# Two-layer encoder trunk with gated attention and Winograd-form feed-forward products

A Trainium2 kernel in Tile, and a series of changes to it. Each change is traced through the code, then its result is given.

The kernel runs `DEPTH` encoder layers over 1280 tokens held feature-major in groups of 512, 512 and 256. Products run on TensorE as high and low float32r halves, and raw weight tiles are loaded, summed by `presum` where the seven-product form needs it, and split by `W.ensure`. In the feed-forward part, `hop` holds the split token operands ("a", "c", "b", "d" and sample tiles), and sixteen `Up` objects multiply them into PSUM tiles that ScalarE and VectorE copy and add into raw outputs. Most 4 KiB tiles share the 48 slots of `spool` under tag "s", and each takes its slot at its first write. The framework tracks accesses to each tile and generates the semaphores, while `tc.manual_schedule()` is in force.

## The inputs

The reference program's inputs, by name, type and shape:

~~~text
x_prompt: float32 [1, 1024, 1024]
x_sample: float32 [1, 256, 1024]
attn_norm_g: float32 [2, 1024]
w_in: float32 [2, 1024, 3840]
q_norm_g: float32 [2, 64]
k_norm_g: float32 [2, 64]
sg_norm_g: float32 [2, 512]
sg_w: float32 [2, 8, 128, 128]
sg_b: float32 [2, 8, 128]
w_branch_a: float32 [2, 512, 1024]
w_branch_b: float32 [2, 512, 1024]
w_mix_out: float32 [2, 1024, 1024]
ffn_norm_g: float32 [2, 1024]
w_up: float32 [2, 1024, 4096]
conv_w: float32 [2, 3, 4096]
conv_b: float32 [2, 4096]
w_down: float32 [2, 2048, 1024]
final_norm_g: float32 [1024]
~~~

## The kernel

This version passes the check below. Parts that the changes do not touch are left out, as marked.

~~~python
import math
from contextlib import ExitStack
import numpy as np
import concourse.bass as bass
import concourse.tile as tile
from concourse import mybir
from concourse._compat import with_exitstack
from concourse.masks import make_identity
F32 = mybir.dt.float32
F32R = mybir.dt.float32r
AF = mybir.ActivationFunctionType
ALU = mybir.AluOpType
AX = mybir.AxisListType
P = 128
D = 1024
S_P, S_S = 1024, 256
NT = S_P + S_S
DEPTH = 2
TILE_ORDER = "mmmmmmAmm2A1t"
LAST_ORDER = "mmmmmmmAm21tAAu3AAv"
DFF = 2048
HD = 64
NH = 8
GRID_W = 64
EPS = 1e-6
GO = (0, 512, 1024)
GN = (512, 512, 256)
GORDER = (2, 0, 1)
NTILE = NT // P
TILES_PER_LAYER = 94
MIX_TILES = 46
SPLITS_PER_LAYER = MIX_TILES + 22 * 4 + 4
CQ, CK, CV, CU, CVS, CGA, CGB = 0, 512, 640, 768, 1280, 1792, 2816
C_ATT, C_FFN, C_FIN, C_SG, C_CW, C_CB = 0, 16, 32, 40, 48, 48 + 192
NCV = 48 + 192 + 64
class FM:
    def __init__(self, alloc, nk, dt, name):
        self.nk, self.dt, self.name, self.alloc = nk, dt, name, alloc
        self.slots = [None, None, None]
    def per(self, g):
        return min(self.nk, 2 if g < 2 else 4)
    def make(self, g):
# ... lines 43 to 48 left out
        return self
    def slot(self, g, i):
        return self.slots[g][i]
    def ch(self, g, k):
        per = self.per(g)
        return self.slots[g][k // per][:, k % per, :]
    def tok(self, t, k):
        g = min(t // 4, 2)
        o = t * P - GO[g]
        return self.ch(g, k)[:, o : o + P]
class FMR:
    def __init__(self, hi, lo, per=2):
        self.h, self.l, self.per, self.n = hi, lo, per, per * len(hi)
    def hi(self, k):
        return self.h[k // self.per][:, k % self.per]
    def lo(self, k):
        return self.l[k // self.per][:, k % self.per]
class SOp:
    def __init__(self, alloc, np, name):
        self.alloc, self.np, self.name = alloc, np, name
        self.a, self.b, self.c, self.d = ([None] * np for _ in range(4))
        self.s = None
    def pair(self, x, i):
        t = getattr(self, x)
        t[i] = [self.alloc([P, 2, 512], F32R, f"{self.name}{x}{j}{i}") for j in "hl"]
        return t[i]
    def b22(self, i):
        self.d[i] = self.alloc([P, 2, 512], F32R, f"{self.name}d{i}")
        return self.d[i]
    def sample(self):
        n = self.np // 2
        self.s = [[self.alloc([P, 4, 256], F32R, f"{self.name}s{j}{i}") for i in range(n)] for j in "hl"]
        return self.s
# ... lines 82 to 87 left out
    def smp(self, k):
        return self.s[0][k // 4][:, k % 4], self.s[1][k // 4][:, k % 4]
LEFT = {"A11": (0, 0), "A21": (0, 1), "A12": (1, 0), "A22": (1, 1), "S2": (2, 0), "S3": (2, 1), "S4": (3, 0), "S1": (3, 1)}
@with_exitstack
def encoder_trunk(ctx, tc, xT, wts, sgw, sgb, cvec, qkg, rope, yT):
    nc = tc.nc
    ctx.enter_context(tc.manual_schedule())
    cpool = ctx.enter_context(tc.tile_pool(name="cpool", bufs=1))
    spool = ctx.enter_context(tc.tile_pool(name="spool", bufs=48))
    tpool = ctx.enter_context(tc.tile_pool(name="tpool", bufs=5))
    smpool = ctx.enter_context(tc.tile_pool(name="smpool", bufs=4))
    dpool = ctx.enter_context(tc.tile_pool(name="dpool", bufs=1, space=bass.MemoryType.DRAM))
    psum = []
    def psum_layout(doubles):
        while psum:
            psum.pop().release()
        if doubles is None:
            return
        for n, bufs in (("p2", doubles), ("p1", 8 - 2 * doubles)):
            if bufs:
                psum.append(
                    tc.alloc_tile_pool(name=n, bufs=bufs, space=bass.MemoryType.PSUM, reuse_waits="tile")
                )
    psum_layout(2)
    def salloc(shape, dt, name):
        return spool.tile(shape, dt, name=name, tag="s")
    def talloc(shape, dt, name):
        return tpool.tile(shape, dt, name=name, tag="t")
    def two():
        return psum[0].tile([P, S_P], F32, name="two", tag="two")
    def one():
        return psum[-1].tile([P, 512], F32, name="one", tag="one")
    ident = cpool.tile([P, P], F32, name="ident")
    make_identity(nc, ident)
    ones_r = cpool.tile([P, P], F32R, name="ones_r")
    ones = ones_r.bitcast(F32)
    nc.vector.memset(ones, 1.0)
    warm = cpool.tile([P, 1], F32, name="warm")
    nc.scalar.activation(out=warm, in_=ones[:, 0:1], func=AF.Identity)
    nhalf = cpool.tile([P, 16], F32, name="nhalf")
    nc.vector.memset(nhalf, -0.5)
    cv = cpool.tile([P, NCV], F32, name="cv")
# ... lines 130 to 138 left out
    class Weights:
# ... lines 140 to 146 left out
        def fetch(self, upto):
            while self.nst < min(upto, DEPTH * TILES_PER_LAYER):
                for _ in self.fetch_parts(1):
                    pass
        def fetch_parts(self, parts):
            i = self.nst
            t = spool.tile([P, 1024], F32, name=f"st{i}", tag="s")
# ... lines 154 to 156 left out
            for j in range(parts):
                c = slice(j * n, (j + 1) * n)
                nc.sync.dma_start(out=t[:, c], in_=wts[i][:, c])
                yield
        def presum(self, eng=None):
            kind, r = plan[self.nsp]
            if kind != "c" or self.summed == r:
                return
            self.summed = r
            eng = eng or nc.gpsimd
            ta, tb = self.st[r], self.st[r + 1]
            a11, a21, a12, a22 = ta[:, :512], ta[:, 512:], tb[:, :512], tb[:, 512:]
            eng.tensor_tensor(out=a22, in0=a21, in1=a22, op=ALU.add)
            eng.tensor_tensor(out=a21, in0=a11, in1=a21, op=ALU.subtract)
            eng.tensor_tensor(out=a11, in0=a22, in1=a11, op=ALU.subtract)
            eng.tensor_tensor(out=a12, in0=a12, in1=a11, op=ALU.subtract)
        def split(self, engs, parts=1):
# ... lines 174 to 182 left out
            hi = spool.tile([P, 1024], F32R, name=f"wh{i}", tag="s")
            lo = spool.tile([P, 1024], F32R, name=f"wl{i}", tag="s")
# ... lines 185 to 187 left out
            for j in range(parts):
# ... lines 189 to 195 left out
                yield
        def ensure(self, upto, engs=None):
            while self.nsp < min(upto, len(plan)):
                for _ in self.split(engs or (nc.gpsimd,)):
                    pass
        def __getitem__(self, i):
            return self.hl[i]
    W = Weights()
    both = (nc.vector, nc.gpsimd)
    def wk(i, j, n):
        hi, lo = W[i]
        return hi[:, j * n : (j + 1) * n], lo[:, j * n : (j + 1) * n]
    def mm3(out, whi, wlo, mhi, mlo, start, stop, more=False):
        nc.tensor.matmul(out=out, lhsT=whi, rhs=mhi, start=start, stop=False, skip_group_check=more)
        nc.tensor.matmul(out=out, lhsT=whi, rhs=mlo, start=False, stop=False, skip_group_check=more)
        nc.tensor.matmul(out=out, lhsT=wlo, rhs=mhi, start=False, stop=stop, skip_group_check=more)
    def split_hi(out, in_):
        nc.scalar.copy(out=out, in_=in_)
    def split_lo(out, in_, hi, eng):
        eng.tensor_tensor(out=out, in0=in_, in1=hi.bitcast(F32), op=ALU.subtract)
    def rsqrt_small(dst, src, n):
        nc.gpsimd.tensor_tensor(out=dst, in0=src, in1=nhalf[:, :n], op=ALU.pow)
    deferred = []
    def pop_deferred():
        if deferred:
            deferred.pop(0)()
    def flush_deferred():
        while deferred:
            deferred.pop(0)()
    rstd_t = cpool.tile([P, 16], F32, name="rstd_t")
    class Norm:
        def __init__(self, x, gcol, hhi, hlo):
            self.x, self.gcol, self.hhi, self.hlo = x, gcol, hhi, hlo
            self.acc, self.diag = {}, {}
            self.rb = None
        def parts(self, g, k):
# ... lines 232 to 239 left out
            )
        def squares(self, g, i, eng=None, later=False):
            n = GN[g]
            eng = eng or nc.gpsimd
            sq = talloc([P, 2, n], F32, f"sq{i}")
            if g < 2:
                src = self.x.slot(g, i)
            else:
                src = self.x.slot(2, i // 2)[:, 2 * (i % 2) : 2 * (i % 2) + 2, :]
            nc.scalar.activation(out=sq, in_=src, func=AF.Square)
            if i == 0:
                self.acc[g] = sq
            def add():
                acc = self.acc[g]
                if i > 0:
                    eng.tensor_tensor(out=acc, in0=acc, in1=sq, op=ALU.add)
                if i == 3:
                    eng.tensor_tensor(out=acc[:, 0], in0=acc[:, 0], in1=acc[:, 1], op=ALU.add)
            if later:
                return add
            add()
        def pair(self, g, i):
            if self.hhi is not None:
                self.parts(g, 2 * i)
                self.parts(g, 2 * i + 1)
            self.squares(g, i)
        def stat(self, g):
            n = GN[g]
            nt = n // P
            acc = self.acc.pop(g)
            ps = one()[:, :n]
            nc.tensor.matmul(out=ps, lhsT=ones, rhs=acc[:, 0], start=True, stop=True)
            own = acc[:, 1].rearrange("p (t n) -> p t n", n=P)
            nc.vector.tensor_tensor(
                out=own, in0=ps.rearrange("p (t n) -> p t n", n=P),
                in1=ident.unsqueeze(1).to_broadcast([P, nt, P]), op=ALU.mult,
            )
            v = smpool.tile([P, 4], F32, name="nv", tag="nv")[:, :nt]
            nc.vector.tensor_reduce(out=v, in_=own, axis=AX.X, op=ALU.add)
            nc.vector.tensor_scalar(
                out=v, in0=v, scalar1=1.0 / D, scalar2=EPS, op0=ALU.mult, op1=ALU.add
            )
            rsqrt_small(rstd_t[:, 4 * g : 4 * g + nt], v, nt)
        def spread(self, g):
            nt = GN[g] // P
            r = rstd_t[:, 4 * g : 4 * g + nt]
            r2 = smpool.tile([P, 2, 4], F32R, name="r2", tag="r2")
            nc.vector.tensor_copy(out=r2[:, 0, :nt], in_=r)
            nc.vector.tensor_tensor(
                out=r2[:, 1, :nt], in0=r, in1=r2[:, 0, :nt].bitcast(F32), op=ALU.subtract
            )
            self.diag[g] = d = talloc([P, 2, nt, P], F32R, "diag")
            for j in range(2):
                nc.vector.tensor_tensor(
                    out=d[:, j], in0=ident.unsqueeze(1).to_broadcast([P, nt, P]),
                    in1=r2[:, j, :nt].bitcast(F32).unsqueeze(2).to_broadcast([P, nt, P]), op=ALU.mult,
                )
        def bcast(self, g):
            n = GN[g]
            ps = one()[:, :n]
            d = self.diag.pop(g)
            for j in range(2):
                nc.tensor.matmul(
                    out=ps, lhsT=ones_r, rhs=d[:, j].rearrange("p a b -> p (a b)"),
                    start=(j == 0), stop=(j == 1),
                )
            if self.rb is None:
                self.rb = talloc([P, NT], F32, "rstd_b")
            nc.scalar.copy(out=self.rb[:, GO[g] : GO[g] + n], in_=ps)
# ... lines 309 to 336 left out
    def times(out, ps, in1):
# ... lines 338 to 342 left out
        ]
    def run(fs):
        for f in fs:
            f()
    def token_rows(ps, t, wi, per, n):
        for k in range(8):
            token_k(ps, t, k, wi, per, n)
            yield k
    def token_k(ps, t, k, wi, per, n):
        whi, wlo = wk(wi + k // per, k % per, n)
        nc.tensor.matmul(out=ps, lhsT=hhi.tok(t, k), rhs=whi, start=(k == 0), stop=False)
        nc.tensor.matmul(out=ps, lhsT=hhi.tok(t, k), rhs=wlo, start=False, stop=False)
        nc.tensor.matmul(out=ps, lhsT=hlo.tok(t, k), rhs=whi, start=False, stop=(k == 7))
    def move_x(src, dst, xx, g, load, only=None):
        per = xx.per(g)
        for i in range(8 // per) if only is None else (only,):
            d = (src if load else dst)[i * per * P : (i + 1) * per * P, GO[g] : GO[g] + GN[g]].rearrange(
                "(c p) n -> p c n", p=P
            )
            if load:
                nc.sync.dma_start(out=xx.slot(g, i), in_=d)
            else:
                nc.sync.dma_start(out=d, in_=xx.slot(g, i))
# ... lines 366 to 393 left out
    for l in range(DEPTH):
# ... lines 395 to 397 left out
        else:
            xs_dram = dpool.tile([D, NT], F32, name="xspill")
# ... lines 400 to 402 left out
        sgw_t = spool.tile([P, 1024], F32, name="sgw_t", tag="s")
        nc.sync.dma_start(out=sgw_t, in_=sgw[l])
        sgb_t = spool.tile([P, 4, P], F32, name="sgb_t", tag="s")
# ... lines 406 to 414 left out
        def vs_post(t):
# ... lines 416 to 420 left out
            ss = smpool.tile([P, 1], F32, name="vss", tag="vss")
            nc.scalar.activation(out=sq, in_=dst, func=AF.Square, accum_out=ss)
            v = smpool.tile([P, 1], F32, name="vv", tag="vv")
# ... lines 424 to 426 left out
            r = smpool.tile([P, 1], F32, name="vr", tag="vr")
# ... lines 428 to 530 left out
        for c in range(8):
            gbi = base + 3 * (c // 2) + (0 if c % 2 == 0 else 2)
            wbi = base + 3 * (c // 2) + 1
            ps = feature_chunk(lambda k: wk(gbi, k, P), hhi, hlo, 8)
            if c % 2 == 0:
                W.ensure(gbi + 4)
            sg = talloc([P, NT], F32, "sgb")
            run(times(sg, ps, norm.rb))
            nc.scalar.activation(out=sg, in_=sg, func=AF.Sigmoid)
            ps = feature_chunk(lambda k: wk(wbi, (c % 2) * 4 + k, P), ushi, uslo, 4)
            if c % 2 == 1:
                W.ensure(gbi + 4)
            run(times(sg, ps, sg))
            d = dpool.tile([P, NT], F32, name=f"tbd{l}_{c}")
            nc.sync.dma_start(out=d, in_=sg)
# ... lines 546 to 548 left out
        for i in range(2):
            r = spool.tile([P, 2, 8, HD], F32, name=f"rope{i}", tag="s")
# ... lines 551 to 561 left out
        for c in range(8):
            ps = feature_chunk(lambda k: wk(base + c, k, P), hhi, hlo, 8)
            W.ensure(base + c + 4)
            sg = talloc([P, NT], F32, "sga")
            run(times(sg, ps, norm.rb))
            nc.scalar.activation(out=sg, in_=sg, func=AF.Sigmoid)
            d = dpool.tile([P, NT], F32, name=f"gad{l}_{c}")
            nc.sync.dma_start(out=d, in_=sg)
            ga_d.append(d)
        def rope1(src, nh, i, t, tmp):
# ... lines 572 to 575 left out
            ss = smpool.tile([P, 8], F32, name="qss", tag="qss")
            r = smpool.tile([P, 8], F32, name="qr", tag="qr")
# ... lines 578 to 589 left out
            rsqrt_small(r[:, :nh], ss[:, :nh], nh)
            nc.gpsimd.tensor_scalar(
                out=r[:, :nh], in0=r[:, :nh], scalar1=rx, scalar2=1.0, op0=ALU.mult, op1=ALU.mult
            )
# ... lines 594 to 602 left out
        def rope2(ts, r, nh):
            t1, sq = ts
            nc.gpsimd.tensor_tensor(out=t1, in0=t1, in1=sq, op=ALU.add)
            t3 = t1.rearrange("p (h d) -> p h d", d=HD)
            nc.gpsimd.tensor_tensor(
                out=t3, in0=t3, in1=r.unsqueeze(2).to_broadcast([P, nh, HD]), op=ALU.mult
            )
            return t3
# ... lines 611 to 625 left out
            def __init__(self, t):
                self.t = t
            def mm(self):
                self.ps = one()
                for _ in token_rows(self.ps, self.t, qi, 2, 512):
                    yield
            def s1(self):
                tmp = talloc([P, 1280], F32, "rt")
                self.t3, self.r = rope1(self.ps, NH, 0, self.t, tmp)
            def s2(self):
                self.t3 = rope2(self.t3, self.r, NH)
# ... lines 637 to 655 left out
            def __init__(self, t):
                self.t = t
            def mm(self):
                self.ps = one()
                for _ in token_rows(self.ps[:, :256], self.t, kvi, 4, 256):
                    pass
# ... lines 662 to 681 left out
            def s2(self):
                self.t3 = rope2(self.t3, self.r, 2)
# ... lines 684 to 700 left out
        class Unit:
# ... lines 702 to 707 left out
            def scores(self, a):
# ... lines 709 to 717 left out
                m = smpool.tile([P, 1], F32, name="mx", tag="mx")
# ... lines 719 to 722 left out
            def expo(self, a):
# ... lines 724 to 729 left out
                s = smpool.tile([P, 1], F32, name="sm", tag="sm")
# ... lines 731 to 735 left out
            def scale(self, a):
                r = smpool.tile([P, 1], F32, name="rs", tag="rs")
                nc.vector.reciprocal(out=r, in_=self.s[a])
                p = self.p[a][:, : self.nk]
                nc.gpsimd.tensor_scalar(
                    out=p, in0=p, scalar1=r, scalar2=1.0, op0=ALU.mult, op1=ALU.mult
                )
            def transposes(self, a):
                nb = self.nk // P
                if self.pT is None and self.t >= 8:
                    pt = talloc([P, 2, 2, 256], F32R, "pTs")
                    self.pT = [[pt[:, 0], pt[:, 1]]]
                elif self.pT is None:
                    self.pT = []
                    for b in range(0, nb, 4):
# ... lines 751 to 754 left out
                for b in range(0, nb, 4):
# ... lines 756 to 761 left out
                    hi = self.pT[b // 4][0][:, :, a * P : (a + 1) * P]
                    lo = self.pT[b // 4][1][:, :, a * P : (a + 1) * P]
                    nc.scalar.copy(out=hi, in_=ps[:, :n])
                    nc.vector.tensor_tensor(
                        out=lo, in0=ps[:, :n], in1=hi.bitcast(F32), op=ALU.subtract
                    )
            def pv(self, part):
# ... lines 769 to 771 left out
                for b in range(nb * part // 2, nb * (part + 1) // 2):
                    kt = b if self.t < 8 else 8 + b
                    lhsT = vG[kt // 4][:, kt % 4, self.kv]
                    for j in range(2):
                        nc.tensor.matmul(
                            out=self.po, lhsT=lhsT, rhs=self.pT[b // 4][j][:, b % 4],
                            start=(b == 0 and j == 0), stop=(b == nb - 1 and j == 1),
                        )
            def out1(self):
                ps = self.po
                self.ot = ot = smpool.tile([P, 2, P], F32, name="ot", tag="ot", bufs=2)
# ... lines 783 to 791 left out
            def out3(self):
# ... lines 793 to 797 left out
                nc.scalar.copy(out=hi, in_=ot[:, 1])
                nc.gpsimd.tensor_tensor(
                    out=olo.tok(self.t, self.hp), in0=ot[:, 1], in1=hi.bitcast(F32), op=ALU.subtract
                )
# ... lines 802 to 804 left out
        def stage(f, n):
            if n < nh:
                u, a = heads[n]
                f(u, a)
        def attention_step(n):
# ... lines 810 to 818 left out
            if n % 2 == 1:
                stage(Unit.scale, n + 1)
            if n >= 6 and n % 2 == 0:
                heads[n - 6][0].out3()
            if n >= 3:
                heads[n - 3][0].pv(1 - n % 2)
            if n >= 5 and n % 2 == 1:
                heads[n - 5][0].out2()
            if n >= 4 and n % 2 == 0:
                heads[n - 4][0].out1()
            stage(Unit.transposes, n)
            stage(Unit.expo, n + 2)
        W.ensure(qi + 2)
        jobs = [KVTile(t) for t in torder] + [QTile(t) for t in torder]
        n = NTILE
        for i, job in enumerate(jobs[:n]):
# ... lines 835 to 839 left out
            job.s1()
        W.ensure(qi + 4, both)
        mm = first_queries(jobs[n], jobs[n + 1])
        next(mm)
        jobs[n - 2].tr()
        jobs[n - 1].s2()
        next(mm)
        jobs[n].s1()
        next(mm)
        jobs[n - 1].tr()
        jobs[n].s2()
# ... lines 851 to 853 left out
        def do(c, i):
            nonlocal step
            if c == "m":
                if i not in mms:
                    mms[i] = jobs[i].mm()
                next(mms[i])
            elif c in "tu":
                jobs[i - 2].tr()
            elif c == "v":
                jobs[i - 1].tr()
            elif c in "23":
                jobs[i - 1].s2()
            elif c == "1":
                jobs[i].s1()
            elif i >= n + 3:
                attention_step(step)
                step += 1
# ... lines 871 to 878 left out
        for n in range(step, nh):
            attention_step(n)
            if 24 <= n < 40:
                if n % 4 == 0:
                    prep = W.split((nc.gpsimd,), 4)
                next(prep)
        units[-3].out3()
        u = units[-2]
# ... lines 887 to 913 left out
        def put(op, k, buf):
            for g in range(3):
                src = buf[:, GO[g] : GO[g] + GN[g]]
                split_hi(op[g].hi(k), src)
                split_lo(op[g].lo(k), src, op[g].hi(k), nc.gpsimd)
        def merge(c, tile_i, op, k, later, mid=None):
            ps = (two(), one())
            for g in (2, 0, 1):
                if g == 1 and mid is not None:
                    mid()
                feature_group(ps, g, lambda k: wk(tile_i, (c % 2) * 4 + k, P), ohi, olo, 4)
            a, b = gates.pop(c)
            def fin():
                put(op, k, a)
                if c + 2 < 8:
                    load_gates(c + 2)
            fs = times(a, ps, a) + [
                lambda: nc.gpsimd.tensor_tensor(out=a, in0=a, in1=b, op=ALU.add),
                fin,
            ]
            if later:
                deferred.extend(fs)
            else:
                run(fs)
        def accumulate(op, g, oc, wblock, xx):
            ps = one()[:, : GN[g]]
            n = op[g].n
            for k in range(n):
                whi, wlo = wblock(oc, k)
                mm3(ps, whi, wlo, op[g].hi(k), op[g].lo(k), k == 0, k == n - 1)
            dst = xx.ch(g, oc)
            nc.vector.tensor_tensor(out=dst, in0=dst, in1=ps, op=ALU.add)
            pop_deferred()
        def round_mid(op, tile_i, xx):
            wblock = lambda oc, k: wk(tile_i + oc // 4, (oc % 4) * 2 + k, P)
            for oc in range(8):
                for g in range(3):
                    accumulate(op, g, oc, wblock, xx)
                if oc % 4 == 3:
                    W.ensure(tile_i + oc // 4 + 4)
            flush_deferred()
        def round_last(op, tile_i, xx, nm, final=False, hook=None, order=None):
            n = op[0].n
            per = 8 // n
            wblock = lambda oc, k: wk(tile_i + oc // per, (oc % per) * n + k, P)
            W.ensure(tile_i + n)
            order = order or ((0, 1, 2) if final else GORDER)
            eng = nc.vector if final else nc.gpsimd
            add = None
            for gi, g in enumerate(order):
                p = order[gi - 1] if gi else None
                for oc in range(8):
                    accumulate(op, g, oc, wblock, xx)
                    if add is not None:
                        add()
                        add = None
                    if hook is not None:
                        hook(gi, g, oc)
                        continue
                    if final and gi and oc == 2:
                        nm.stat(p)
                        nm.spread(p)
                    if final and gi and oc == 3 + gi:
                        nm.bcast(p)
                        deferred.extend(nm.finish(p, yT))
                    if not final and gi == 1 and oc == 4:
                        nm.stat(p)
                    if oc % 2 == 1:
                        if nm.hhi is not None:
                            nm.parts(g, oc - 1)
                            nm.parts(g, oc)
                        if final:
                            add = nm.squares(g, oc // 2, eng, True)
                        elif gi > 0:
                            nm.squares(g, oc // 2, eng)
                    if not final and gi == 0 and oc == 7:
                        for i in range(4):
                            nm.squares(g, i, eng)
                    if not final and gi == 2 and oc == 1:
                        nm.spread(order[0])
                    if gi == 2 and oc % per == per - 1:
                        W.ensure(tile_i + 4 + oc // per + 1, (nc.vector,))
            if final:
                add()
                pop_deferred()
                nm.stat(2)
                flush_deferred()
                nm.spread(2)
                nm.bcast(2)
                run(nm.finish(2, yT))
            flush_deferred()
        load_gates(0)
# ... lines 1006 to 1013 left out
        merge(1, wi, m0, 1, False)
        W.ensure(wi + 4)
        m1 = operand(2, "m1")
        merge(2, wi + 1, m1, 0, False)
        merge(3, wi + 1, m1, 1, True)
        W.ensure(wi + 5)
        round_mid(m0, wi + 2, x)
        m0 = None
        m2 = operand(4, "m2")
        for c in range(4, 8):
            merge(c, wi + 4 + (c - 4) // 2, m2, c - 4, c == 7)
            if c % 2 == 1:
                W.ensure(wi + 8 + (c - 4) // 2)
        round_mid(m1, wi + 6, x)
        kG = vG = qT = m1 = None
        norm = Norm(x, C_FFN + 8 * l, None, None)
        hop = SOp(salloc, 4, "h")
        xs2 = dpool.tile([D, NT], F32, name="xmid")
        def hnorm(g, k):
            xk = x.ch(g, k)
            nc.vector.scalar_tensor_tensor(
                out=xk, in0=xk, scalar=cv[:, norm.gcol + k : norm.gcol + k + 1],
                in1=norm.rb[:, GO[g] : GO[g] + GN[g]], op0=ALU.mult, op1=ALU.mult,
            )
        def split2(t, src, eng):
            split_hi(t[0], src)
            split_lo(t[1], src, t[0], eng)
        def h_sample(i):
            for k in range(4 * i, 4 * i + 4):
                hnorm(2, k)
            if i == 0:
                hop.sample()
            split2((hop.s[0][i], hop.s[1][i]), x.slot(2, i), nc.gpsimd)
        def h_pair(g, i):
            for k in (2 * i, 2 * i + 1):
                hnorm(g, k)
        def split_both(t, src):
            split_hi(t[0], src)
            return [
                lambda j=j, e=e: split_lo(t[1][:, j], src[:, j], t[0][:, j], e)
                for j, e in ((0, nc.vector), (1, nc.gpsimd))
            ]
        def b22(o, i, op, eng):
            d = op.b22(i)
            split_hi(d[:, 0], o[:, 1])
            split_lo(d[:, 1], o[:, 1], d[:, 0], eng)
        def sums_first(e, o, eng):
            eng.tensor_tensor(out=e[:, 0], in0=o[:, 0], in1=e[:, 0], op=ALU.subtract)
            eng.tensor_tensor(out=o[:, 0], in0=o[:, 1], in1=o[:, 0], op=ALU.subtract)
            eng.tensor_tensor(out=o[:, 1], in0=o[:, 1], in1=e[:, 0], op=ALU.subtract)
        def sum_t4(e, o, eng):
            eng.tensor_tensor(out=e[:, 1], in0=e[:, 1], in1=o[:, 1], op=ALU.subtract)
        def h_hook(gi, g, oc):
            i = oc // 2
            if oc % 2 == 1 and not (g == 2 and oc % 4 == 1):
                move_x(None, xs2, x, g, False, only=i if g < 2 else oc // 4)
            if oc % 2 == 1:
                norm.squares(g, i, nc.gpsimd if gi == 2 and oc < 4 else nc.vector)
            if gi == 0:
                if oc % 2 == 1:
                    W.ensure(wi + 13 + i)
            elif gi == 1:
                if oc == 2:
                    norm.stat(1)
                elif oc == 3:
                    norm.spread(1)
                    W.presum()
                elif oc == 5:
                    norm.bcast(1)
                    W.ensure(wi + 17)
                elif oc > 5:
                    h_pair(1, oc - 6)
            else:
                if oc == 0:
                    norm.stat(2)
                    h_pair(1, 2)
                elif oc == 1:
                    norm.spread(2)
                    h_pair(1, 3)
                elif oc == 2:
                    norm.bcast(2)
                    h_sample(0)
                elif oc == 3:
                    h_sample(1)
                elif oc < 6:
                    for q in (2 * oc - 8, 2 * oc - 7):
                        b22(x.slot(1, q), q, hop, nc.gpsimd)
                    if oc == 5:
                        W.ensure(wi + 18)
        W.ahead = 4
        round_last(m2, wi + 8, x, norm, hook=h_hook, order=(1, 2, 0))
        wi += 12
        m2 = ohi = olo = None
        class Product:
            def __init__(self, v, b0, op):
                self.v, self.b0, self.op = v, b0, op
                self.x = self.y = self.z = self.s = None
            def w(self, what, i):
                t, half = LEFT[what]
                hi, lo = W[self.v[t]]
                o = half * 512 + (self.b0 + i) * P
                return hi[:, o : o + P], lo[:, o : o + P]
            def mm(self, out, left, right, more=False):
                for i in range(self.op.np):
                    whi, wlo = self.w(left, i)
                    bhi, blo = self.op.get(right, i)
                    mm3(out, whi, wlo, bhi, blo, not more and i == 0, i == self.op.np - 1, more)
            def first(self):
                self.x, self.y = one(), one()
                for i in range(self.op.np):
                    for out, left, right in ((self.x, "A11", "B11"), (self.y, "A12", "B21")):
                        mm3(out, *self.w(left, i), *self.op.get(right, i), i == 0, i == self.op.np - 1)
            def direct_steps(self):
                self.s = one()
                n = 2 * self.op.np
                for m, ws in enumerate((("A11", "A12"), ("A21", "A22"))):
                    out = self.s[:, 256 * m : 256 * m + 256]
                    for k in range(n):
                        mm3(out, *self.w(ws[k % 2], k // 2), *self.op.smp(k), k == 0, k == n - 1)
                        if k % (n // 2) == n // 2 - 1:
                            yield
            def direct(self):
                for _ in self.direct_steps():
                    pass
            def p6(self):
                self.mm(self.x, "S2", "T2", True)
            def p5(self):
                self.z = one()
                self.mm(self.z, "S1", "T1")
            def p7(self):
                self.mm(self.x, "S3", "T3", True)
            def p4(self):
                self.mm(self.y, "A22", "T4")
            def p3(self):
                self.mm(self.z, "S4", "B22", True)
        final = l == DEPTH - 1
        actd = dpool.tile([DFF, NT], F32, name="actd")
        class Up:
            def __init__(self, j, v):
                self.j, self.p = j, Product(v, 0, hop)
                self.raw = [None, None]
                self.raw_s = None
                self.dst = [None, None]
                self.tap = [None, None]
# ... lines 1158 to 1165 left out
            def part(self, m, half):
                return self.alloc_raw(m)[:, 512 * half : 512 * half + 512]
            def snap(self, m, half):
                nc.scalar.copy(out=self.part(m, half), in_=self.p.x)
            def add(self, m, half, ps, src=None):
                o = self.part(m, half)
                nc.vector.tensor_tensor(out=o, in0=o if src is None else src, in1=ps, op=ALU.add)
            def sample(self):
                if self.raw_s is None:
                    self.raw_s = salloc([P, 2, S_S], F32, "raw_s")
                nc.scalar.copy(out=self.raw_s, in_=self.p.s.rearrange("p (m n) -> p m n", n=S_S))
            def c22(self):
                self.snap(1, 0)
                self.add(1, 1, self.p.z, self.part(1, 0))
            def c21(self):
                self.add(1, 0, self.p.y)
            def c12(self):
                self.add(0, 1, self.p.z)
            def conv(self, m):
                c = self.j + 16 * m
                c0 = C_CW + l * 96 + c
                w0, w1, w2 = (cv[:, c0 + 32 * i : c0 + 32 * i + 1] for i in range(3))
                bias = cv[:, C_CB + l * 32 + c : C_CB + l * 32 + c + 1]
                d = self.dst[m] = talloc([P, NT], F32, "conv")
                r, rs = self.raw[m], self.raw_s[:, m]
                nc.scalar.activation(out=d[:, :S_P], in_=r, func=AF.Identity, scale=w1, bias=bias)
                nc.scalar.activation(out=d[:, S_P:], in_=rs, func=AF.Identity, scale=w1, bias=bias)
                self.tap[m] = (w0, w2)
# ... lines 1194 to 1203 left out
            def gelu(self):
                nc.scalar.activation(out=self.dst[0], in_=self.dst[0], func=AF.Gelu_apprx_tanh)
# ... lines 1206 to 1210 left out
        class Round:
            def __init__(self, r, alloc):
                self.r, self.alloc = r, alloc
                self.op = SOp(salloc, 2, f"a{r}")
            def load(self):
# ... lines 1216 to 1223 left out
                nc.sync.dma_start(out=self.sm, in_=actd[rows, S_P:].rearrange("(c p) n -> p c n", p=P))
            def sample(self):
                s = self.op.sample()
                split2((s[0][0], s[1][0]), self.sm, nc.vector)
            def a(self, i):
                split2(self.op.pair("a", i), self.e[i], nc.vector)
            def sums(self, i):
                b22(self.o[i], i, self.op, nc.vector)
                sums_first(self.e[i], self.o[i], nc.vector)
                sum_t4(self.e[i], self.o[i], nc.vector)
            def b(self, i):
                split2(self.op.pair("b", i), self.e[i], nc.vector)
            def c(self, i):
                split2(self.op.pair("c", i), self.o[i], nc.vector)
            def direct(self):
                n = f"a{self.r}"
                g = [[[None] * 2, [None] * 2] for _ in range(2)]
                def step(h, i):
                    t = [salloc([P, 2, 512], F32R, f"{n}{j}{h}{i}") for j in "hl"]
                    g[h][0][i], g[h][1][i] = t
                    split2(t, (self.e, self.o)[h][i], nc.vector)
                self.sample()
                for h in range(2):
                    for i in range(2):
                        step(h, i)
                return [FMR(*g[0]), FMR(*g[1]), FMR(self.op.s[0], self.op.s[1], 4)]
        v0 = wi
        psum_layout(0)
        def group_tiles(j):
            return [v0 + i for i in ((0, 1, 4, 5), (2, 3, 6, 7))[j]] if j < 2 else [v0 + 4 * j + i for i in range(4)]
        ups = [Up(j, group_tiles(j)) for j in range(2)]
        d0, d1 = (u.p.direct_steps() for u in ups)
        next(d0)
        next(d0)
        norm.stat(0)
        next(d0)
        next(d0)
        norm.spread(0)
        next(d1)
        norm.bcast(0)
        for _ in d1:
            pass
        los = []
        for i in range(4):
            h_pair(0, i)
            run(los)
            los = split_both(hop.pair("a", i), x.slot(0, i))
        run(los)
        for u in ups:
            u.p.first()
        los = []
        for i in range(4):
            sums_first(x.slot(0, i), x.slot(1, i), nc.vector)
            sum_t4(x.slot(0, i), x.slot(1, i), nc.gpsimd)
            run(los)
            los = split_both(hop.pair("c", i), x.slot(1, i))[::-1]
            if i == 2:
                ups[0].snap(0, 0)
        run(los)
        for i in range(4):
            e = x.slot(0, i)
            h, lo = hop.pair("b", i)
            for j, eng in ((0, nc.vector), (1, nc.gpsimd)):
                split_hi(h[:, j], e[:, j])
                split_lo(lo[:, j], e[:, j], h[:, j], eng)
        for u in ups:
            u.sample()
        ups[1].snap(0, 0)
        W.presum(nc.vector)
        W.ensure(v0 + 7)
        x = None
        for u in ups:
            u.add(0, 0, u.p.y)
        prev = None
        rounds = [Round(r, salloc if r == 0 else talloc) for r in range(4)]
        for j in range(16):
            v = v0 + 4 * j
            if j < 2:
                u = ups[j]
            else:
                u = Up(j, group_tiles(j))
                u.p.first()
                u.p.direct()
            if j == 1:
                u.p.p6()
                u.snap(0, 1)
            if j > 0:
                prev.conv(0)
                prev.conv(1)
                if j > 1:
                    u.snap(0, 0)
                    W.ensure(v + 4)
                prev.taps(0)
                prev.gelu()
                if j > 1:
                    u.add(0, 0, u.p.y)
                prev.taps(1)
                prev.act()
                if j > 1:
                    u.sample()
                W.ensure(v + 5)
            if j == 15:
                rounds[0].load()
                for i in range(2):
                    rounds[0].a(i)
                rounds[0].sample()
            if j != 1:
                u.p.p6()
                u.snap(0, 1)
            u.p.p5()
            u.p.p7()
            u.c22()
            W.ensure(v + (8 if j == 0 else 6))
            W.presum()
            u.p.p4()
            u.c21()
            u.p.p3()
            u.c12()
            prev = u
        x = FM(salloc, 8, F32, "xd")
        for g in (0, 2, 1):
            x.make(g)
            move_x(xs2, None, x, g, True)
        for i in range(2):
            rounds[0].sums(i)
        for i in range(2):
            rounds[0].c(i)
            rounds[0].b(i)
        prev.conv(0)
        prev.conv(1)
        W.ensure(v0 + 68)
        prev.taps(0)
        prev.gelu()
        prev.taps(1)
        prev.act()
        hop = prev = u = None
        def add_x(g, k, ps):
            dst = x.ch(g, k)
            nc.vector.tensor_tensor(out=dst, in0=dst, in1=ps, op=ALU.add)
        wi = v0 + 64
        last = None
        for r in range(3):
            rd = rounds[r]
            nx = rounds[r + 1]
            for q in range(2):
                ps = [Product(range(wi, wi + 4), 2 * m, rd.op) for m in range(2)]
                for m, p in enumerate(ps):
# ... lines 1371 to 1376 left out
                    add_x(2, k + 1, p.s[:, 256:])
                    if q == 0 and m == 0:
                        nx.load()
                    if m == 0:
                        W.ensure(wi + 4)
                W.ensure(wi + 5)
                if q == 1 and r < 2:
                    for i in range(2):
                        nx.b(i)
                for m, p in enumerate(ps):
                    k = 4 * q + 2 * m
                    p.p6()
                    add_x(1, k, p.x)
                    p.p5()
# ... lines 1391 to 1393 left out
                    if m == 1:
                        W.ensure(wi + 6)
                        W.presum()
                        if q == 1 and r < 2:
                            for i in range(2):
                                nx.c(i)
# ... lines 1400 to 1403 left out
                    add_x(1, k, p.z)
                if q == 0 and r < 2:
                    for i in range(2):
                        nx.a(i)
                    nx.sample()
                    for i in range(2):
                        nx.sums(i)
                elif q == 1 and r == 2:
                    last = nx.direct()
                wi += 4
# ... lines 1414 to 1426 left out
    def cols(w, c0, n, ks):
        return w[ks, :, c0 : c0 + n].transpose(1, 0, 2).reshape(P, -1)
    def kblock(w, c0):
        return cols(w, c0, P, slice(0, 8))
# ... lines 1431 to 1434 left out
    def branch(w, c):
        w4 = w.reshape(4, P, D)
        return np.concatenate([cols(w4, (c + j) * P, P, slice(0, 4)) for j in range(2)], axis=1)
# ... lines 1438 to 1447 left out
    def rnd(w, r):
        wr = w.reshape(-1, P, D)[2 * r : 2 * r + 2]
        a = wr.reshape(2, P, 8, P).transpose(1, 2, 0, 3)
        return [a[:, :4].reshape(P, 1024), a[:, 4:].reshape(P, 1024)]
# ... lines 1452 to 1457 left out
    def last4(w):
        w = w.transpose(1, 2, 0, 3)
        return [w[:, 2 * i : 2 * i + 2].reshape(P, 1024) for i in range(4)]
# ... lines 1461 to 1504 left out
    def fcol(v):
        return v.reshape(-1, P).T
# ... lines 1507 to 1521 left out
_INS = ["xT", "wts", "sgw", "sgb", "cvec", "qkg", "rope"]
def kernel(**inputs):
# ... lines 1524 to 1531 left out
    for name in _INS:
        arr = lay[name]
        arrays[f"in_{name}_dram"] = arr
        args.append(
            nc.dram_tensor(f"in_{name}_dram", arr.shape, mybir.dt.from_np(arr.dtype), kind="ExternalInput").ap()
        )
    args.append(nc.dram_tensor("out_0_dram", (D, NT), F32, kind="ExternalOutput").ap())
# ... lines 1539 to 1547 left out
~~~

## The check

Each version is built for the chip and then run in the instruction-level simulator with its race detector on. The run must end, and the outputs must be finite and agree with the reference within bounds. A version can fail by a data race (a PSUM bank conflict among them), a semaphore race, a deadlock, NaN or inf, wrong values, a read of memory that it has not written, or a refusal by the build. The simulator fills memory that was never written with NaN and refuses most reads of bytes that still belong to an earlier tile. Tile gives a tile its slot at its first write; tiles of one tag take their slots in the order in which the code first writes them, while other ready work may be reordered; a deadlock over slots is found when the kernel is built.

## Change 1, to the kernel above

~~~diff
--- before.py
+++ after.py
@@ -1072,13 +1072,14 @@
             if gi == 0:
                 if oc % 2 == 1:
                     W.ensure(wi + 13 + i)
+                if oc == 7:
+                    W.presum()
             elif gi == 1:
-                if oc == 2:
+                if oc == 1:
                     norm.stat(1)
                 elif oc == 3:
                     norm.spread(1)
-                    W.presum()
-                elif oc == 5:
+                elif oc == 4:
                     norm.bcast(1)
                     W.ensure(wi + 17)
                 elif oc > 5:
@@ -1277,15 +1278,19 @@
             sum_t4(x.slot(0, i), x.slot(1, i), nc.gpsimd)
             run(los)
             los = split_both(hop.pair("c", i), x.slot(1, i))[::-1]
-            if i == 2:
-                ups[0].snap(0, 0)
         run(los)
+        ups[0].snap(0, 0)
         for i in range(4):
             e = x.slot(0, i)
             h, lo = hop.pair("b", i)
-            for j, eng in ((0, nc.vector), (1, nc.gpsimd)):
-                split_hi(h[:, j], e[:, j])
-                split_lo(lo[:, j], e[:, j], h[:, j], eng)
+            split_hi(h[:, 0], e[:, 0])
+            split_lo(lo[:, 0], e[:, 0], h[:, 0], nc.vector if i % 2 else nc.gpsimd)
+        for i in range(4):
+            e = x.slot(0, i)
+            sum_t4(e, x.slot(1, i), nc.vector)
+            h, lo = hop.b[i]
+            split_hi(h[:, 1], e[:, 1])
+            split_lo(lo[:, 1], e[:, 1], h[:, 1], nc.gpsimd)
         for u in ups:
             u.sample()
         ups[1].snap(0, 0)
@@ -1304,9 +1309,6 @@
                 u = Up(j, group_tiles(j))
                 u.p.first()
                 u.p.direct()
-            if j == 1:
-                u.p.p6()
-                u.snap(0, 1)
             if j > 0:
                 prev.conv(0)
                 prev.conv(1)
@@ -1327,9 +1329,8 @@
                 for i in range(2):
                     rounds[0].a(i)
                 rounds[0].sample()
-            if j != 1:
-                u.p.p6()
-                u.snap(0, 1)
+            u.p.p6()
+            u.snap(0, 1)
             u.p.p5()
             u.p.p7()
             u.c22()
~~~

The change advances `W.presum` and group 1's `norm.stat` and `norm.bcast`, splits the `hop` "b" halves in two loops with a `sum_t4` in the second, and gives `p6` one place. Two things are to be checked: whether `x.slot(0, i)[:, 1]` has had `x.slot(1, i)[:, 1]` subtracted exactly once when its half is split, and whether `spool` can hold all "b" pairs while those `x` slots are still read.

The "c" loop keeps `sum_t4(x.slot(0, i), x.slot(1, i), nc.gpsimd)`, which leaves B21 − T2 in `x.slot(0, i)[:, 1]`. The second new loop runs `sum_t4(e, x.slot(1, i), nc.vector)` before splitting that half, so T2 is subtracted twice. That fault shows only in a run; slots are settled earlier, at the build.

Tag "s" has 48 slots. Later products still read 8 "a", 8 "c", 4 "d" and 4 sample tiles of `hop`: 24. Splits `v0 + 1` and `v0 + 3` (A22 for `p4`), `v0 + 4` and `v0 + 5` hold 8. With `W.ahead = 4`, four raw tiles are held for later splits. Eight `x` tiles make 44, and "b" pairs 0 and 1 make 48.

Pair 2's `split_hi(h[:, 0], e[:, 0])` therefore waits. The `x` tiles are last read in the second loop. There ScalarE's second-half copies queue behind pair 2's copy, and VectorE's `sum_t4` behind pair 3's `split_lo`, since `tc.manual_schedule()` keeps each engine's instructions in the written order. Weights and `hop` are consumed later still. No slot returns.

Verdict: it deadlocks.

Result: the version deadlocked.

~~~text
DeadlockException: Deadlock detected!
Tile hbh2_8535 (needed by I-8537, InstTensorCopy from kernel.py::213) is waiting for a slot of tag 's' of pool 'spool' (bufs=48); all of that tag's slots are held by hah0_8411, hah1_8418, hah2_8425, hah3_8432, hal0_8412, hal1_8419, hal2_8426, hal3_8433, hbh0_8527, hbh1_8531, hbl0_8528, hbl1_8532, hch0_8493, hch1_8502, hch2_8511, hch3_8520, hcl0_8494, hcl1_8503, hcl2_8512, hcl3_8521, hd0_8219, hd1_8222, hd2_8243, hd3_8246, hsh0_8175, hsh1_8176, hsl0_8177, hsl1_8178, st48_7799, st49_7801, st50_8049, st51_8253, wh47_7870, wh49_7943, wh50_8045, wh51_8249, wl47_7871, wl49_7944, wl50_8046, wl51_8250 [cut]
If the tiles on a line above must be live at the same time, raise bufs= for their tag or give some of them another tag.
  line 1540, in kernel: with _tile.TileContext(nc) as tc:
~~~

## Change 2, to the kernel above

~~~diff
--- before.py
+++ after.py
@@ -1072,13 +1072,14 @@
             if gi == 0:
                 if oc % 2 == 1:
                     W.ensure(wi + 13 + i)
+                if oc == 7:
+                    W.presum()
             elif gi == 1:
-                if oc == 2:
+                if oc == 1:
                     norm.stat(1)
                 elif oc == 3:
                     norm.spread(1)
-                    W.presum()
-                elif oc == 5:
+                elif oc == 4:
                     norm.bcast(1)
                     W.ensure(wi + 17)
                 elif oc > 5:
@@ -1277,9 +1278,8 @@
             sum_t4(x.slot(0, i), x.slot(1, i), nc.gpsimd)
             run(los)
             los = split_both(hop.pair("c", i), x.slot(1, i))[::-1]
-            if i == 2:
-                ups[0].snap(0, 0)
         run(los)
+        ups[0].snap(0, 0)
         for i in range(4):
             e = x.slot(0, i)
             h, lo = hop.pair("b", i)
@@ -1304,9 +1304,6 @@
                 u = Up(j, group_tiles(j))
                 u.p.first()
                 u.p.direct()
-            if j == 1:
-                u.p.p6()
-                u.snap(0, 1)
             if j > 0:
                 prev.conv(0)
                 prev.conv(1)
@@ -1327,9 +1324,8 @@
                 for i in range(2):
                     rounds[0].a(i)
                 rounds[0].sample()
-            if j != 1:
-                u.p.p6()
-                u.snap(0, 1)
+            u.p.p6()
+            u.snap(0, 1)
             u.p.p5()
             u.p.p7()
             u.c22()
~~~

The change advances `W.presum` and group 1's `stat` and `bcast`, puts `ups[0].snap(0, 0)` after the "c" loop, and runs `p6` at one place for every `j`. Two things are to be checked: whether `W.presum` finds a "c" entry at `W.nsp` whose raw tiles no plain split still has to read, and whether each `snap(0, 0)` reads `p.x` before `p6` accumulates into it.

The `gi == 0` hooks at `oc` 1, 3, 5 and 7 run `W.ensure(wi + 13 + i)` for `i` 0 to 3, and the new `W.presum()` follows the last, with `W.nsp` at `wi + 16`. As `wi += 12` comes later, that is `v0 + 4`, the S2 and S3 tile in `group_tiles(0)`. Plain splits `v0` to `v0 + 3` are already issued, so the in-place sums are tracked behind their reads, and `W.ensure(wi + 17)` comes at `gi == 1`. `norm.stat(1)` at `oc == 1` follows all four `squares` of group 1.

`p6` adds S2·T2 onto A11·B11 in `p.x`. Both `ups` have `snap(0, 0)` before the `j` loop; for `j > 1` it stands inside `if j > 0`, above the single `u.p.p6()`. The copy's read is thus tracked before the matmul's write. `p.x` fills one bank, and the Trainium skill's PSUM page says a matmul without the first flag adds where the bit is set. `W.ensure(v0 + 7)` has split S2 for `j == 1`. `u.snap(0, 1)` still precedes `p7`.

Verdict: it passes the check.

Result: the version passed the check.

## Change 3, on top of change 2

~~~diff
--- before.py
+++ after.py
@@ -1275,7 +1275,6 @@
         los = []
         for i in range(4):
             sums_first(x.slot(0, i), x.slot(1, i), nc.vector)
-            sum_t4(x.slot(0, i), x.slot(1, i), nc.gpsimd)
             run(los)
             los = split_both(hop.pair("c", i), x.slot(1, i))[::-1]
         run(los)
@@ -1283,9 +1282,14 @@
         for i in range(4):
             e = x.slot(0, i)
             h, lo = hop.pair("b", i)
-            for j, eng in ((0, nc.vector), (1, nc.gpsimd)):
-                split_hi(h[:, j], e[:, j])
-                split_lo(lo[:, j], e[:, j], h[:, j], eng)
+            split_hi(h[:, 0], e[:, 0])
+            split_lo(lo[:, 0], e[:, 0], h[:, 0], nc.vector if i % 2 else nc.gpsimd)
+        for i in range(4):
+            e = x.slot(0, i)
+            sum_t4(e, x.slot(1, i), nc.vector)
+            h, lo = hop.b[i]
+            split_hi(h[:, 1], e[:, 1])
+            split_lo(lo[:, 1], e[:, 1], h[:, 1], nc.gpsimd)
         for u in ups:
             u.sample()
         ups[1].snap(0, 0)
~~~

The change moves `sum_t4` from the "c" loop to a new loop on `nc.vector`, and splits the first halves of all `hop` "b" pairs before the second halves. Two things are to be checked: whether `x.slot(0, i)[:, 1]` holds the T4 sum when its half is split, and whether `spool` has slots for all four "b" pairs while `x.slot(0, i)` and `x.slot(1, i)` await later reads.

`sums_first` leaves T2 in `x.slot(1, i)[:, 1]` and does not touch `x.slot(0, i)[:, 1]`. The new loop's `sum_t4(e, x.slot(1, i), nc.vector)` subtracts T2 once, before `split_hi(h[:, 1], e[:, 1])` reads the half. The T4 value is right.

Both `x` groups now stay live through that second loop: 8 slots of tag "s". `hop` holds 8 "a", 8 "c", 4 "d" and 4 sample tiles for later products: 24. Splits `v0 + 1`, `v0 + 3`, `v0 + 4` and `v0 + 5` hold 8, and `W.ahead = 4` keeps 4 raw tiles. That is 44; "b" pairs 0 and 1 fill all 48. Even without the two raw tiles beyond `ups[1]`, four pairs would need 50.

The high tile of pair 2 waits on ScalarE for a slot. Pair 0's second-half copy queues behind it, and `sum_t4` for pair 0 queues on VectorE behind pair 3's `split_lo`, since `tc.manual_schedule()` keeps each engine's instructions in the written order. `W.presum(nc.vector)` and the products come later still. Every holder waits behind pair 2, and pair 2 waits for a holder.

Verdict: it deadlocks.

Result: the version deadlocked.

~~~text
DeadlockException: Deadlock detected!
Tile hbh2_8531 (needed by I-8533, InstTensorCopy from kernel.py::213) is waiting for a slot of tag 's' of pool 'spool' (bufs=48); all of that tag's slots are held by hah0_8411, hah1_8418, hah2_8425, hah3_8432, hal0_8412, hal1_8419, hal2_8426, hal3_8433, hbh0_8523, hbh1_8527, hbl0_8524, hbl1_8528, hch0_8492, hch1_8500, hch2_8508, hch3_8516, hcl0_8493, hcl1_8501, hcl2_8509, hcl3_8517, hd0_8219, hd1_8222, hd2_8243, hd3_8246, hsh0_8175, hsh1_8176, hsl0_8177, hsl1_8178, st48_7799, st49_7801, st50_8049, st51_8253, wh47_7870, wh49_7943, wh50_8045, wh51_8249, wl47_7871, wl49_7944, wl50_8046, wl51_8250 [cut]
If the tiles on a line above must be live at the same time, raise bufs= for their tag or give some of them another tag.
  line 1539, in kernel: with _tile.TileContext(nc) as tc:
~~~

## Change 4, on top of change 2

~~~diff
--- before.py
+++ after.py
@@ -1275,7 +1275,6 @@
         los = []
         for i in range(4):
             sums_first(x.slot(0, i), x.slot(1, i), nc.vector)
-            sum_t4(x.slot(0, i), x.slot(1, i), nc.gpsimd)
             run(los)
             los = split_both(hop.pair("c", i), x.slot(1, i))[::-1]
         run(los)
~~~

The change removes the `sum_t4` call on `nc.gpsimd` from the loop that runs `sums_first` and splits the `hop` "c" pairs. Two things are to be checked: whether `spool` releases the `x.slot(1, i)` slots in time for the "b" pairs that follow, and whether `x.slot(0, i)[:, 1]` holds the value that `p4` needs as "T4" when the "b" split reads it.

`x.slot(1, i)` is read by `sums_first` and by the "c" split, whose deferred low halves are issued by `run(los)` before `ups[0].snap(0, 0)`. All four of its slots can then go. At the "b" loop, tag "s" holds 24 `hop` tiles, 8 weight halves, 4 raw tiles under `W.ahead = 4` and the 4 tiles `x.slot(0, i)`: 40. The four "b" pairs need 8, which makes 48, so `spool` suffices.

`sums_first` writes `e[:, 0]`, `o[:, 0]` and `o[:, 1]`, never `e[:, 1]`. `x.slot(0, i)[:, 1]` therefore still holds B21, as `h_pair(0, i)` left it, when `split_hi(h[:, j], e[:, j])` reads it for `j` = 1. The removed line would have made it B21 − T2.

`p4` then forms A22·B21 in `p.y`, and `c21` adds it to `part(1, 0)`. That quadrant, feature chunk `j + 16` for tokens 0 to 511, is off by the whole product A22·T2 for every `Up`, which is no rounding matter. The sample tokens use `direct_steps`, which reads `hop.s`, and stay right. The output for the first 1024 tokens misses its bound.

Verdict: it gives wrong values.

Result: the version gave wrong values.

~~~text
output 0 (1, 1024, 1024): relative error 4.800e-01 (under 2e-2 is asked for); farthest at (0, 312, 298): 4.88435697555542 for -4.568999290466309
output 1 (1, 256, 1024): relative error 3.496e-06 (under 2e-2 is asked for); farthest at (0, 56, 847): -1.1068971157073975 for -1.1068090200424194
~~~
